# A change to a kernel

A Trainium2 kernel in raw Bass. Each change is traced through the code before it is run; then its result is given, and at the end why.

## The inputs

From the reference program:

~~~python
D_MODEL = 1024
BATCH = 1
SEQ = 1024
DEPTH = 1
GLA_HEADS = 4
GLA_DK = 64
GLA_DV = 128
GLA_GATE_RANK = 16
GLA_GATE_TAU = 16.0
GLA_CHUNK = 64
DIFF_HEADS = 4
DIFF_DH = 64
DIFF_DV = 2 * DIFF_DH
ROPE_THETA = 500000.0
ROPE_DIM = DIFF_DH // 4
Q_BLOCK = 128
NEG_INF = -1e30
GLA_QK_W = GLA_HEADS * GLA_DK
GLA_V_W = GLA_HEADS * GLA_DV
DIFF_QK_W = DIFF_HEADS * 2 * DIFF_DH
DIFF_V_W = DIFF_HEADS * DIFF_DV
IN_SIZES = (GLA_QK_W, GLA_QK_W, GLA_V_W, GLA_V_W, GLA_GATE_RANK,
            DIFF_QK_W, DIFF_QK_W, DIFF_V_W, D_MODEL, D_MODEL)
D_IN = sum(IN_SIZES)
N_GROUPS = 4
EXPERTS_PER_GROUP = 8
N_EXPERTS = N_GROUPS * EXPERTS_PER_GROUP
TOP_K = 2
D_EXPERT = 512
MOE_BLOCK = 128
NORM_EPS = 1e-6
N_MOD = 6
kernel_name = "hybrid_gla_diffattn_hmoe_block"
~~~

The reference program's inputs, by name, type and shape:

~~~text
x: float32 [1, 1024, 1024]
c: float32 [1, 1024]
positions: int32 [1, 1024]
ada_w: float32 [1, 1024, 6144]
ada_b: float32 [1, 6144]
norm1_g: float32 [1, 1024]
norm2_g: float32 [1, 1024]
w_in: float32 [1, 1024, 5136]
gla_alpha_up: float32 [1, 16, 256]
gla_alpha_b: float32 [1, 256]
gla_out_g: float32 [1, 128]
diff_q_g: float32 [1, 64]
diff_k_g: float32 [1, 64]
diff_lq1: float32 [1, 64]
diff_lk1: float32 [1, 64]
diff_lq2: float32 [1, 64]
diff_lk2: float32 [1, 64]
diff_out_g: float32 [1, 128]
w_branch_a: float32 [1, 512, 1024]
w_branch_b: float32 [1, 512, 1024]
w_out: float32 [1, 1024, 1024]
router_group_w: float32 [1, 1024, 4]
router_group_b: float32 [1, 4]
router_expert_w: float32 [1, 1024, 32]
router_expert_b: float32 [1, 32]
expert_w1: float32 [1, 32, 1024, 512]
expert_w3: float32 [1, 32, 1024, 512]
expert_w2: float32 [1, 32, 512, 1024]
~~~

## The kernel

This version passes the check below. Parts that the changes do not touch are left out, as marked.

~~~python
from contextlib import ExitStack
import numpy as np
import concourse.bass as bass
from concourse import mybir
ALU = mybir.AluOpType
ACT = mybir.ActivationFunctionType
AX = mybir.AxisListType
F32 = mybir.dt.float32
BF16 = mybir.dt.bfloat16
I32 = mybir.dt.int32
U32 = mybir.dt.uint32
ds = bass.ds
P = 128
T = 1024
D = 1024
NT = T // P
KT = D // P
NH = 4
DK = 64
# ... lines 20 to 42 left out
GROUPS = [r for r in range(NE) for _ in range(PARTS[r])]
# ... lines 44 to 82 left out
c_ld early_ld small_ld fills_done consts_done mask0 ada_ld0 ada_ld1 ada_ld2 ada_ld3 ada_done
cact_1 rows_tr mod1_ps mod1_done rope_step rope_arg rope_sin
lam_done
x_ld0 x_ld1 x_sq sd_ready rs_ready x_norm x_tr h_evd h_eva
w_ld proj_mm proj_free
# ... lines 88 to 103 left out
def build(nc, io, out):
    with ExitStack() as ctx:
# ... lines 106 to 109 left out
        x_ld, xh_ld = [s["x_ld0"], s["x_ld1"]], [s["xh_ld0"], s["xh_ld1"]]
# ... lines 111 to 114 left out
        xn_rows = nc.dram_tensor("xn_rows", [T, D], F32, kind="Internal").ap()
        wr_rows = nc.dram_tensor("wr_rows", [D, NR], F32, kind="Internal").ap()
        PS = ctx.enter_context(nc.psum_tensor("PS", [P, 8, 512], F32))
        def bank(b, n=1):
            return PS[:, b:b + n, :].rearrange("p b n -> p (b n)")
        R1 = sb("R1", [P, 12288])
        HT = sb("HT", [P, 8192])
# ... lines 122 to 124 left out
        WK = sb("WK", [P, 4096])
        ident = sb("ident", [P, P])
# ... lines 127 to 131 left out
        onesf = sb("onesf", [P, P])
# ... lines 133 to 142 left out
        cact = sb("cact", [P, 4, KT])
        S1 = sb("S1", [P, KT])
        A1 = sb("A1", [P, KT])
        S2 = sb("S2", [P, KT])
        A2 = sb("A2", [P, KT])
        gate = sb("gate", [P, 2, D])
        stat = sb("stat", [P, 4, 2])
        stat_sq = WK[0:NE, 2048:2048 + NE]
# ... lines 151 to 155 left out
        xstat = sso[:, 1, 0:2 * NT].rearrange("p (x t) -> p x t", x=2)
        dec = sb("dec", [P, NT * 4])
        dcur = sb("dcur", [P, 2, 4])
        iota_m, tie_c, bcols = dec, dcur[:, 0, 0:1], dec[:, 0:2 * KT]
# ... lines 160 to 215 left out
        before = R2[:, 6464:6528].bitcast(BF16)
# ... lines 217 to 220 left out
        ssqk = WK[:, 768:896]
        rqk = WK[:, 896:1024].rearrange("p (t c) -> p t c", t=NT)
# ... lines 223 to 226 left out
        hT = HT[:, :].rearrange("p (k t) -> p k t", k=KT)
        acc = R2[:, 0:6144].rearrange("p (g n) -> p g n", g=3)
        aw = [R4[:, 2048 * i:2048 * (i + 1)] for i in range(4)]
        wring = R3[:, :].rearrange("p (r k n) -> p r k n", r=2, k=KT)
        x_all = R1[:, 0:8192].rearrange("p (t n) -> p t n", t=NT)
        ropeb = WK[:, 0:768]
        junk = [WK[:, 2048 + 1024 * i:2048 + 1024 * (i + 1)] for i in range(2)]
# ... lines 234 to 238 left out
        attnT = [WK[:, 1024 * i:1024 * (i + 1)] for i in range(2)]
        oaT = R4[:, 0:4096].rearrange("p (h t) -> p h t", h=NH)
        obT = R4[:, 4096:8192].rearrange("p (h t) -> p h t", h=NH)
        alrT = WK[0:RANK + 1, 2048:3072]
        wr_shift = WK[:, 3072:3072 + KT * NR].rearrange("p (k n) -> p k n", k=KT)
# ... lines 244 to 249 left out
        gl = [WK[:, 0:2304], R4[:, 0:2304]]
# ... lines 251 to 259 left out
        hq = [[hT[:, 4 * k:4 * k + 4, 512 * h:512 * h + 512] for h in range(2)] for k in range(2)]
        T1, T2, T3, T4 = U[:, 1, 0:4, :], U[:, 1, 4:8, :], WK[:, 0:2048].rearrange("p (k t) -> p k t", k=4), hq[0][1]
        Sm = [R1[:, 512 * i:512 * (i + 1)] for i in range(4)]
        Smk = [x.rearrange("p (k n) -> p k n", k=4) for x in Sm]
        early = [[[WK[:, 2304 + 512 * half:2816 + 512 * half] for half in range(2)],
# ... lines 265 to 271 left out
        xn = [WK[:, 1024 * i:1024 * (i + 1)] for i in range(2)]
        h2T = [WK[:, 2048 + 1024 * i:3072 + 1024 * i].rearrange("p (k t) -> p k t", k=KT) for i in range(2)]
        ew = [HT[:, 0:4096], HT[:, 4096:8192], R3[:, 0:4096], R3[:, 4096:8192], R1[:, 4096:8192], R4[:, 0:4096],
              R1[:, 0:4096], R1[:, 8192:12288], R4[:, 4096:8192], WK[:, :]]
# ... lines 276 to 284 left out
        x_v = io["x"].rearrange("(t p) n -> t p n", p=P)
# ... lines 286 to 292 left out
        def wait_apart(e, *waits):
            values = [v if isinstance(v, int) else e.to_reg(v) for _, v in waits]
            e.wait_ge(s["consts_done"], 1)
            for (sem, _), v in zip(waits, values):
                e.wait_ge(sem, v)
        block = ctx.enter_context(nc.Block())
        @block.sync
        def _(sp_):
            e = sp_
            n_small = {"early_ld": 0, "small_ld": 0}
            def small(dst, src, loaded="small_ld"):
                n_small[loaded] += 1
# ... lines 305 to 316 stand in the diff
            for r, nm in ((16, "diff_q_g"), (17, "diff_k_g")):
                for c in range(2):
                    small(rows[r:r + 1, c * DK + ROPE:(c + 1) * DK], vec(nm)[:, ROPE:DK], "early_ld")
            small(rows[18:19, :], vec("gla_out_g"), "early_ld")
# ... lines 321 to 331 stand in the diff
            small(gpre[:, 1, :], io["diff_k_g"][0:ROPE].partition_broadcast(P))
            for j, nm in enumerate(("diff_lq1", "diff_lk1", "diff_lq2", "diff_lk2")):
                small(lq[:, j, :], io[nm].partition_broadcast(P))
            small(rbias[:, 0:NG], io["router_group_b"].partition_broadcast(P))
            small(rbias[:, NG:NR], io["router_expert_b"].partition_broadcast(P))
            small(wr[:, :, 0:NG], io["router_group_w"].rearrange("(p k) n -> p k n", p=P))
            small(wr[:, :, NG:NR], io["router_expert_w"].rearrange("(p k) n -> p k n", p=P))
            small(A2[:, :], io["norm2_g"].rearrange("(p k) -> p k", p=P))
            small(aup[0:RANK, :], io["gla_alpha_up"])
            small(aup[RANK:RANK + 1, :], vec("gla_alpha_b"))
            small(wlr, w_in_v[:, :, O_GLR:O_GLR + RANK])
            assert n_small == {"early_ld": N_EARLY, "small_ld": N_SMALL}
            e.wait_ge(s["w_ld"], 16)
            e.dma_start(wring[:, 1], w_in_v[:, :, O_DK:O_DK + HW]).then_inc(s["w_ld"], 16)
# ... lines 346 to 348 left out
            def load_section(n, off):
                e.wait_ge(s["w_ld"], 16 * n)
                e.wait_ge(s["proj_mm"], NT * (n - 1))
                e.dma_start(wring[:, n % 2], w_in_v[:, :, off:off + HW]).then_inc(s["w_ld"], 16)
# ... lines 353 to 373 left out
            e.wait_ge(s["proj_mm"], NT * 5)
            load_gates(0, 1, 0)
            load_branches(0, 1, 32)
            e.wait_ge(s["proj_mm"], NT * 6)
# ... lines 378 to 405 left out
            for u in range(2):
                e.dma_start(xh[u], x_v[u]).then_inc(xh_ld[u], 16)
# ... lines 408 to 414 left out
            with e.Fori(0, NT // 2 - 1) as i:
                for u in range(2):
# ... lines 417 to 419 left out
                    e.dma_start(xh[u], x_v[2 * i + u + 2]).then_inc(xh_ld[u], 16)
# ... lines 421 to 460 left out
        def _(e):
            e.memset(rows, 1.0)
            e.memset(aup, 0.0).then_inc(s["fills_done"], 1)
            e.memset(ident[:, :], 0.0)
# ... lines 465 to 467 left out
            e.memset(onesf[:, :], 1.0)
# ... lines 469 to 471 left out
            e.affine_select(out=ident[:, :], in_=ident[:, :], compare_op=ALU.not_equal, fill=1.0,
# ... lines 473 to 486 left out
            e.tensor_copy(identb[:, :], ident[:, :]).then_inc(s["mask0"], 1)
# ... lines 488 to 492 left out
            e.memset(WK[0:32, 2048:3072], 1.0).then_inc(s["alr_ones"], 1)
# ... lines 494 to 590 left out
                                         bass.IndirectOffsetOnAxis(tig[:, :], 0),
                                         bounds_check=T - 1, oob_is_err=False).then_inc(xg_ld[0], 16)
                    wait_apart(e, (s["m_y"], NB + j + 2), (s["sc_done"], 16 * (SEG_END[NB - 1] + j)))
                    e.indirect_dma_start(out, bass.IndirectOffsetOnAxis(tis[:, :], 0), yb[0], None,
                                         compute_op=ALU.add, bounds_check=T - 1, oob_is_err=False).then_inc(s["sc_done"], 16)
                    wait_apart(e, (s["sc_done"], 16 * (SEG_END[NB - 1] + j + 1)))
        @block.tensor
        def _(e):
            def mm(o, l, r, a=True, z=True):
                return nc.tensor.matmul(o, l, r, start=a, stop=z)
            e.wait_ge(s["early_ld"], 16 * N_EARLY)
            e.wait_ge(s["consts_done"], 1)
# ... lines 603 to 638 stand in the diff
            for j in range(KT):
                mm(bank(0)[:, j:j + 1], acc[:, 1, 1024 + j:2048:KT], onesf[:, 0:1])
            for j in range(KT):
                last = mm(bank(0)[:, 8 + j:9 + j], acc[:, 2, j:1024:KT], onesf[:, 0:1])
            last.then_inc(s["mods_ps"], 1)
            def glr(half):
                for k in range(KT):
                    last = mm(bank(1 + 2 * half)[0:RANK, :], wlr[:, k, :], hT[:, k, half * 512:(half + 1) * 512],
                              k == 0, k == KT - 1)
                last.then_inc(s["glr_mm"], 1)
            e.wait_ge(s["proj_free"], 4 + 2 * NT)
            glr(0)
            e.wait_ge(s["gates_done"], 1)
            for t in range(NT):
# ... lines 653 to 656 left out
                for h in range(2 * NH):
                    last = nc.tensor.transpose(bank(4 + 2 * (t % 2) + h // NH)[:, (h % NH) * P:(h % NH + 1) * P],
                                               U[:, h // NH, t, (h % NH) * P:(h % NH + 1) * P], ident[:, :])
# ... lines 660 to 662 left out
            def section_tile(n, i, k0=0, k1=KT):
                if k0 == 0:
                    e.wait_ge(s["w_ld"], 16 * (n + 1))
                    e.wait_ge(s["proj_free"], 4 + n * NT + i)
                for k in range(k0, k1):
                    last = mm(bank(7), hT[:, k, i * P:(i + 1) * P], wring[:, n % 2, k, :], k == 0, k == KT - 1)
                if k1 == KT:
                    last.then_inc(s["proj_mm"], 1)
            def attend(h, n, values_in=None):
# ... lines 672 to 686 left out
                def turn(i):
                    e.wait_ge(s["att_a"], h * NT + i + 3)
                    e.wait_ge(s["aT_done"], h * NT + i + 1)
                    for j in range(i + 1):
                        last = nc.tensor.transpose(bank(4 + j // 4)[:, (j % 4) * P:(j % 4 + 1) * P],
                                                   attn[i % 2][:, j * P:(j + 1) * P], ident[:, :])
                    last.then_inc(s["att_tr"], 1)
                def weigh(i):
                    e.wait_ge(s["aT_done"], h * NT + i + 2)
                    e.wait_ge(s["att_o_done"], h * NT + i + 2)
                    if values_in is not None:
                        e.wait_ge(s["proj_free"], values_in + i)
# ... lines 699 to 705 left out
                section_tile(n, 0, 0, KT // 2)
                scores(1)
                section_tile(n, 0, KT // 2, KT)
                turn(0)
                for i in range(1, NT - 1):
                    scores(i + 1)
                    section_tile(n, i)
# ... lines 713 to 715 left out
                section_tile(n, NT - 1, 0, KT - tail)
                turn(NT - 1)
                weigh(NT - 2)
                if tail:
                    section_tile(n, NT - 1, KT - tail, KT)
# ... lines 721 to 724 left out
            for k in range(KT):
                last = mm(bank(7)[:, 0:NR], onesf[:, :], wr_shift[:, k, :], k == 0, k == KT - 1)
# ... lines 727 to 733 left out
            def early_gate(f, x, half, b):
                e.wait_ge(gw_ld[1 - f], 32)
                for k in range(KT):
                    last = mm(bank(b), gw[1 - f][:, 8 * x + k, :], hT[:, k, ds(half * 512, 512)], k == 0, k == KT - 1)
# ... lines 738 to 740 left out
            e.wait_ge(s["proj_free"], 4 + 6 * NT)
            early_gate(1, 1, 0, 7)
            def turn_ob(t):
# ... lines 744 to 746 left out
                for h in range(NH):
                    last = nc.tensor.transpose(bank(4 + t % 2)[:, h * P:(h + 1) * P], o_att[:, h, t, :], ident[:, :])
# ... lines 749 to 785 left out
            def gla_first(t, u):
                e.wait_ge(s["gla_in"], t + 1)
                e.wait_ge(s["gla_qkT"], t + 1)
                for x in range(4):
                    src = (qin, kin)[x // 2][u][:, (x % 2) * P:(x % 2 + 1) * P]
                    last = nc.tensor.transpose(bank(0)[:, x * P:(x + 1) * P], src, ident[:, :])
# ... lines 792 to 843 left out
            def turn_oa(t):
# ... lines 845 to 847 left out
                for h in range(NH):
                    last = nc.tensor.transpose(bank(4 * (t % 2))[:, h * P:(h + 1) * P],
                                               U[:, 2, t, h * P:(h + 1) * P], ident[:, :])
# ... lines 851 to 867 left out
            def gate_pair(i, u):
# ... lines 869 to 887 left out
                for half in range(2):
                    tok = slice(half * 512, (half + 1) * 512)
# ... lines 890 to 913 left out
            def turn_x1(t, u, half):
                e.wait_ge(s["x1_ready"], 2 * t + half + 1)
                e.wait_ge(s["h2_evd" if half else "h2_eva"], t + 1)
                for k in range(4 * half, 4 * half + 4):
                    last = nc.tensor.transpose(bank(4 + half)[:, (k % 4) * P:(k % 4 + 1) * P],
                                               xh[u][:, k * P:(k + 1) * P], ident[:, :])
# ... lines 920 to 938 left out
            def fixed_ranks(t0, t1):
                e.wait_ge(s["mask0"], 7)
                for x in range(2):
                    o = bank(7)[:, 32 * x + 4 * t0:32 * x + 4 * t1]
                    mm(o, before, choice_b[:, t0:t1, 0:NE:EPG], True, False)
                    last = mm(o, onesb, prior_b[:, t0:t1, 0:NE:EPG], False, x == 0)
                    if x == 1:
                        last = mm(o, onesb[0:1, :], off_b[0:1, 4 * t0:4 * t1], False, True)
                last.then_inc(s["rt_sums_mm"], 1)
            def first_slots(x, b, t0, t1):
                for t in range(t0, t1):
# ... lines 950 to 979 left out
            mm(bank(6)[:, 0:96], onesf[0:NE, :], row3.rearrange("p x e -> p (x e)"))
            mm(bank(6)[0:NE, 128:129], earl, extra)
            mm(bank(6)[:, 96:128], kmat, onehot_e).then_inc(s["rt_sums_mm"], 1)
            def rows_in(n, u, k):
# ... lines 984 to 986 left out
                for j in range(KT):
                    last = nc.tensor.transpose(bank(j // 4)[:, (j % 4) * P:(j % 4 + 1) * P],
                                               xg[u][:, j * P:(j + 1) * P], ident[:, :])
# ... lines 990 to 1003 left out
            def turn_hh(n):
                e.wait_ge(s["m_hh"], n + 2)
                e.wait_ge(s["m_hhT"], n + 1)
                for j in range(4):
                    last = nc.tensor.transpose(bank(4)[:, j * P:(j + 1) * P], hh[:, j * P:(j + 1) * P], ident[:, :])
# ... lines 1009 to 1021 left out
            def slot_tables(k):
# ... lines 1023 to 1025 left out
                if k == 1:
                    last = mm(bank(5)[:, 448:448 + MAXOV + 1], onesf[0:NE, :], ovf_oh[:, 0:MAXOV + 1])
                last.then_inc(s["rt_sums_mm"], 1)
            def shifted_slots():
                e.wait_ge(s["tab_done"], 4)
                e.wait_ge(s["ovf_ready"], 1)
                for x in range(3):
                    last = mm(bank(5)[0:P - G * (x + 1), 96 + x * NB:96 + (x + 1) * NB], ident[:, G * (x + 1):P], tab_gap[:, 0:NB])
# ... lines 1034 to 1069 left out
                    for half in range(2):
                        for k in range(4):
                            last = mm(bank(6 + half), hhT[:, k, :], ew_down[2][:, k, half * 512:(half + 1) * 512], k == 0, k == 3)
                    last.then_inc(s["m2_mm"], 1)
        @block.scalar
        def _(e):
            def act(o, i, f, **kw):
                return nc.scalar.activation(o, i, f, **kw)
            for sem, n in ((s["h_eva"], 2), (s["proj_free"], 4), (s["exp_done"], 1), (s["aT_done"], 1), (s["gla_qkT"], 1),
                           (s["gla_o_done"], 1), (s["h2_eva"], 1), (s["m_eva"], 1), (s["m_hhT"], 1), (s["scores_ready"], 1),
                           (s["m2_mm"], 1)):
                e.sem_inc(sem, n)
# ... lines 1082 to 1124 stand in the diff
            act(sincos[:, 0].rearrange("p t f -> p (t f)"), ang[:, 3, :], ACT.Sin)
            act(sincos[:, 1].rearrange("p t f -> p (t f)"), ang[:, 2, :], ACT.Sin).then_inc(s["rope_sin"], 1)
            for t in range(4, NT):
                section_tile(t)
            for t in range(NT):
                e.wait_ge(s["proj_mm"], NT + t + 1)
                act(U[:, 1, t, :], bank(t % 4), ACT.Copy).then_inc(s["proj_free"], 1)
                e.wait_ge(s["proj_free"], 4 + NT + t + 1)
                e.wait_ge(s["qk_sum"], t + 1)
                act(junk[t % 2].rearrange("p (x n) -> p x n", x=2), U[:, 0:2, t, :], ACT.Square).then_inc(s["qk_sq"], 1)
                e.wait_ge(s["qk_sum"], t + 3)
                act(ssqk[:, 16 * t:16 * t + 16], ssqk[:, 16 * t:16 * t + 16], ACT.Sqrt, scale=1.0 / DK,
                    bias=EPS).then_inc(s["sd_ready"], 1)
# ... lines 1138 to 1146 left out
            for t in range(NT):
                e.wait_ge(s["qk_tr"], t + 1)
                act(qT[:, :, t * P:(t + 1) * P], bank(4 + 2 * (t % 2)).rearrange("p (h t) -> p h t", h=NH),
                    ACT.Copy, scale=gcols[:, 16:17]).then_inc(s["qT_done"], 1)
# ... lines 1151 to 1153 left out
            def attend(h, between):
                def exps(i):
                    e.wait_ge(s["nmax_ready"], h * NT + i + 1)
                    e.wait_ge(s["att_a"], h * NT + i + 1)
                    for c in range(2):
                        last = act(E[:, i % 2, c, 0:(i + 1) * P], bank(2 * c, 2)[:, 0:(i + 1) * P], ACT.Exp,
                                   scale=DK ** -0.5, bias=att_nm[:, i % 2, c:c + 1],
                                   accum_out=att_sum[:, i % 2, c:c + 1])
# ... lines 1162 to 1170 left out
            def section_read(n, i, dst):
                e.wait_ge(s["proj_mm"], n * NT + i + 1)
                act(dst, bank(7), ACT.Copy).then_inc(s["proj_free"], 1)
            def ob_square(h, i, unused):
                return act(unused[:, DV * i:DV * (i + 1)], qT[:, ds(h, 1), i * P:(i + 1) * P].rearrange("p o d -> p (o d)"),
                           ACT.Square, accum_out=sso[:, 0, ds(h * NT + i, 1)])
# ... lines 1177 to 1189 left out
            act(sso[:, 0, :], sso[:, 0, :], ACT.Sqrt, scale=1.0 / DV, bias=EPS).then_inc(s["sd_ready"], 1)
# ... lines 1191 to 1193 left out
            act(sp, sp, ACT.Exp, scale=-1.0).then_inc(s["z_step"], 1)
# ... lines 1195 to 1201 left out
            for t in range(NT):
                e.wait_ge(s["ob_tr"], t + 1)
                act(obT[:, :, t * P:(t + 1) * P], bank(4 + t % 2).rearrange("p (h t) -> p h t", h=NH),
                    ACT.Copy, scale=gcols[:, 19:20]).then_inc(s["obT_done"], 1)
# ... lines 1206 to 1211 left out
            act(R2[:, 4096:6144], bank(0, 4), ACT.Exp, scale=-1.0).then_inc(s["eb_done"], 1)
# ... lines 1213 to 1224 left out
            def oa_square(t, u):
                wait_apart(e, (s["gla_o_done"], t + 2), (s["oa_sum"], t + 1))
                act(oa2[u], U[:, 2, t, :], ACT.Square).then_inc(s["oa_sq"], 1)
# ... lines 1228 to 1230 left out
            with e.Fori(0, 2) as i:
                for u in range(2):
                    gla_read(2 * i + u + 1, 1 - u)
                    early_sigmoid(2 * i + u + 4, (WK[:, ds(2304 + 512 * i, 512)], R2[:, ds(512 * i, 512)])[u], 7)
                    gla_out(2 * i + u)
                    oa_square(2 * i + u, u)
            def gate_silu(t0, n):
                act(U[:, 0, ds(t0, n)], U[:, 0, ds(t0, n)], ACT.Silu).then_inc(s["oa_silu"], 1)
# ... lines 1239 to 1251 left out
            act(sso[:, 1, :], sso[:, 1, :], ACT.Sqrt, scale=1.0 / DV, bias=EPS).then_inc(s["sd_ready"], 1)
            for t in range(NT):
                e.wait_ge(s["oa_tr"], t + 1)
                act(oaT[:, :, t * P:(t + 1) * P], bank(4 * (t % 2)).rearrange("p (h t) -> p h t", h=NH),
                    ACT.Copy, scale=gcols[:, 18:19]).then_inc(s["oaT_done"], 1)
# ... lines 1257 to 1263 left out
            def x1_square(t, u, half):
                c = slice(half * 512, (half + 1) * 512)
                e.wait_ge(s["x1_ready"], 2 * t + half + 1)
                act(xn[u][:, c], xh[u][:, c], ACT.Square, accum_out=stat[:, 2 * half, u:u + 1]).then_inc(s["x1_sq"], 1)
            def x1_norm(t, u):
                e.wait_ge(s["x1_sq"], 2 * t + 2)
                e.wait_ge(s["x1_rs"], 2 * t + 1)
                act(stat[:, 3, u:u + 1], stat[:, 2, u:u + 1], ACT.Sqrt, scale=1.0 / D, bias=stat[:, 1, u:u + 1]).then_inc(s["x1_sd"], 1)
                e.wait_ge(s["x1_rs"], 2 * t + 2)
                act(xn[u][:, 512:D].rearrange("p (k q) -> p q k", k=4), xh[u].rearrange("p (q k) -> p q k", k=KT)[:, :, 4:KT],
                    ACT.Copy, scale=stat[:, 2, u:u + 1]).then_inc(s["xn2_ready"], 1)
# ... lines 1275 to 1297 left out
            def rows_read(n, u):
                e.wait_ge(s["m_tr"], n + 3)
                for k in range(4):
                    last = act(xT[u][:, 4 + k, :], bank(1)[:, k * P:(k + 1) * P], ACT.Identity,
                               scale=A2[:, 4 + k:5 + k], bias=S2[:, 4 + k:5 + k])
# ... lines 1303 to 1328 left out
        def _(e):
            v = nc.vector
            def tt(o, a, b, op):
                return v.tensor_tensor(o, a, b, op)
            def tsc(o, a, c1, op0, c2=None, op1=None):
                if op1 is None:
                    return v.tensor_scalar(o, a, c1, None, op0)
                return v.tensor_scalar(o, a, c1, c2, op0, op1)
            def stt(o, a, c, b, op0, op1):
                return v.scalar_tensor_tensor(out=o, in0=a, scalar=c, in1=b, op0=op0, op1=op1)
            def spread(a, shape):
                return a.to_broadcast(shape)
            for sem, n in ((s["qk_sum"], 2), (s["att_a"], 2), (s["att_o"], 2), (s["att_tr"], 2), (s["att_o_done"], 2),
                           (s["oa_sum"], 2), (s["gla_sc"], 2), (s["gla_o"], 2), (s["gla_out_state"], 1),
                           (s["g_free"], 4), (s["mo_gated"], 4), (s["h2_evd"], 1), (s["rt_mm"], 2),
                           (s["rt_done"], 1), (s["m_tr"], 2), (s["m_evd"], 1), (s["m_hh"], 1), (s["m2_tr"], 1),
                           (s["m_y"], 1), (xn_st[0], 16), (xn_st[1], 16)):
                e.sem_inc(sem, n)
            e.wait_ge(s["cact_1"], 1)
            tsc(cact[:, 2, :], cact[:, 1, :], 1.0, ALU.add).then_inc(s["cact_1"], 1)
            e.wait_ge(s["cact_1"], 2)
            v.reciprocal(cact[:, 1, :], cact[:, 2, :]).then_inc(s["cact_1"], 1)
# ... lines 1351 to 1360 stand in the diff
            ada(0, 1)
            e.wait_ge(s["rows_tr"], 1)
            v.tensor_copy(gcols[:, 0:19], bank(0)[:, 0:19])
            tsc(gcols[:, 19:20], bank(0)[:, 19:20], 1.0 - LAMBDA_INIT, ALU.mult)
            v.tensor_copy(bcols[:, 0:KT], bank(0)[:, 20:20 + KT])
# ... lines 1366 to 1396 stand in the diff
                                              scale=1.0, scalar=0.0, op0=ALU.mult, op1=ALU.add,
                                              accum_out=lam[:, j:j + 1])
            last.then_inc(s["lam_done"], 1)
            n_rope = [0]
            def rope(ins):
                n_rope[0] += 1
                ins.then_inc(s["rope_step"], 1)
                e.wait_ge(s["rope_step"], n_rope[0])
            def wrapped(x, tmp):
                for op, lim, turn in ((ALU.is_gt, PI, -2 * np.pi), (ALU.is_lt, -PI, 2 * np.pi)):
                    rope(tsc(tmp, x, lim, op, float(turn), ALU.mult))
                    rope(tt(x, x, tmp, ALU.add))
                rope(tsc(x, x, PI, ALU.min, -PI, ALU.max))
            rope(v.tensor_copy(posf[:, :], pos[:, :]))
            angv = ang[:, 0, :].rearrange("p (t f) -> p t f", f=HALF)
            for f in range(HALF):
                last = tsc(angv[:, :, f], posf[:, :], INV_FREQ[f], ALU.mult)
            rope(last)
            rope(tsc(angi, ang[:, 0, :], float(1 / (2 * np.pi)), ALU.mult))
            rope(v.tensor_copy(ang[:, 1, :], angi))
            rope(stt(ang[:, 2, :], ang[:, 1, :], -TWO_PI_HI, ang[:, 0, :], ALU.mult, ALU.add))
            rope(stt(ang[:, 2, :], ang[:, 1, :], -TWO_PI_LO, ang[:, 2, :], ALU.mult, ALU.add))
            wrapped(ang[:, 2, :], ang[:, 1, :])
# ... lines 1420 to 1428 stand in the diff
            tsc(lam[:, 4:5], lam[:, 5:6], -LAMBDA_INIT, ALU.add).then_inc(s["lam_done"], 1)
            for j in range(4, KT):
                ada(1, j)
            for j in range(KT):
                ada(2, j)
            e.wait_ge(s["rope_sin"], 1)
            pre = ropeb[:, 0:256]
            x1, x2 = (pre.rearrange("p (c d) -> p c d", d=ROPE)[:, :, HALF * j:HALF * (j + 1)] for j in range(2))
            prod = [ropeb[:, 256 + 128 * j:384 + 128 * j].rearrange("p (c d) -> p c d", d=HALF) for j in range(4)]
            by_x = [ropeb[:, 256 + 128 * j:384 + 128 * j].rearrange("p (x c d) -> p x c d", x=2, d=HALF) for j in range(4)]
            def rope_tile(t, u):
# ... lines 1440 to 1448 stand in the diff
                tt(pre.rearrange("p (x h d) -> p x h d", x=2, h=8),
                   qk[:, :, :, 0:ROPE],
                   spread(gpre[:, :, :].rearrange("p x (o d) -> p x o d", o=1), [P, 2, 8, ROPE]), ALU.mult).then_inc(s["rope_in"], 1)
                e.wait_ge(s["rope_in"], t + 1)
                cos, sin = (spread(sincos[:, j, t, :].rearrange("p (o f) -> p o f", o=1), [P, 16, HALF]) for j in range(2))
                for o, a, b in zip(prod, (x1, x2, x2, x1), (cos, sin, cos, sin)):
                    last = tt(o, a, b, ALU.mult)
                last.then_inc(s["rope_prod"], 1)
                e.wait_ge(s["rope_prod"], t + 1)
                tt(qk[:, :, :, 0:HALF], by_x[0], by_x[1], ALU.subtract)
                tt(qk[:, :, :, HALF:ROPE], by_x[2], by_x[3], ALU.add).then_inc(s["rope_done"], 1)
            with e.Fori(0, NT // 2) as i:
# ... lines 1461 to 1464 left out
            stt(A2[:, :], bank(0)[:, KT:2 * KT], 1.0, A2[:, :], ALU.add, ALU.mult).then_inc(s["mods_col"], 1)
# ... lines 1466 to 1479 left out
            with e.Fori(0, NH) as h:
# ... lines 1481 to 1485 left out
                def combine(i):
# ... lines 1487 to 1489 left out
                    v.reciprocal(att_rc[:, i % 2, 0:2], att_sum[:, i % 2, :]).then_inc(s["att_r"], 1)
                    e.wait_ge(s["att_r"], h * NT + i + 1)
                    stt(att_rc[:, i % 2, 2:3], att_rc[:, i % 2, 1:2], att_sum[:, i % 2, 0:1], lam[:, 4:5],
# ... lines 1493 to 1495 left out
                    stt(attn[i % 2][:, 0:n], E[:, i % 2, 1, 0:n], att_rc[:, i % 2, 2:3], E[:, i % 2, 0, 0:n],
                        ALU.mult, ALU.add).then_inc(s["att_a"], 1)
                def finish(i):
                    e.wait_ge(s["att_o"], h * NT + i + 3)
                    tsc(qT[:, ds(h, 1), i * P:(i + 1) * P].rearrange("p o d -> p (o d)"), bank(6)[:, 0:DV], att_rc[:, i % 2, 0:1], ALU.mult).then_inc(s["att_o_done"], 1)
                row_max(0)
                for i in range(NT):
                    if i + 1 < NT:
                        row_max(i + 1)
                    combine(i)
                    if i >= 1:
                        finish(i - 1)
# ... lines 1508 to 1516 stand in the diff
            e.wait_ge(s["z_step"], 4)
            stt(sp, bank(0, 4), 0.0, sp, ALU.min, ALU.subtract).then_inc(s["g_done"], 1)
            e.wait_ge(s["dec_done"], 1)
            e.wait_ge(s["gla_zero"], 1)
            def gla_scale(t, u, first=False):
                e.wait_ge(s["gla_sc"], t + 1)
                if first:
                    e.wait_ge(s["eb_done"], 2)
                stt(qin[u], U[:, 1, t, 0:256], DK ** -0.5, EB[:, t, :], ALU.mult, ALU.mult)
                if first:
                    e.wait_ge(s["eb_done"], 3)
                tt(kin[u], U[:, 1, t, 256:512], ENB[:, t, :], ALU.mult)
# ... lines 1529 to 1531 left out
            def gla_state(t, u):
# ... lines 1533 to 1536 left out
                for pr in range(2):
                    last = stt(S_mid[u][:, pr, :], S_in[u][:, pr, :], dcur[:, u, 2 * pr:2 * pr + 1],
# ... lines 1539 to 1542 left out
                for pr in range(2):
                    last = stt(S_in[1 - u][:, pr, :], S_mid[u][:, pr, :], dcur[:, u, 2 * pr + 1:2 * pr + 2],
# ... lines 1545 to 1558 left out
                gla_state(t, u)
                gla_mask(t, u)
            gla_scale(0, 0, True)
            gla_tile(0, 0)
            gla_tile(1, 1)
            oa_sums(0, 0)
            with e.Fori(1, NT // 2 - 1) as i:
                for u in range(2):
                    gla_tile(2 * i + u, u)
                    oa_sums(2 * i + u - 1, 1 - u)
            gla_scale(NT - 1, 1)
            for t in (NT - 2, NT - 1):
                gla_state(t, t % 2)
# ... lines 1572 to 1580 stand in the diff
                    o = U[:, 2, t, hd * DV:(hd + 1) * DV]
                    last = stt(o, o, sso[:, 1, t * NH + hd:t * NH + hd + 1], U[:, 0, t, hd * DV:(hd + 1) * DV], ALU.mult, ALU.mult)
                last.then_inc(s["oa_norm"], 1)
            tt(T1, hq[0][1], hq[0][0], ALU.subtract).then_inc(s["st_t"], 1)
            tt(T3, hq[1][1], hq[0][1], ALU.subtract).then_inc(s["st_t"], 1)
            def weight_sums(i, u):
                j = 2 * i + u - 2
                w = gw[u].rearrange("p k n -> p (k n)")
                w11, w12, w21, w22 = (w[:, 512 * x:512 * x + 512] for x in range(4))
                e.wait_ge(gw_ld[u], 64 * i + 32)
                tt(Sm[0], w21, w22, ALU.add).then_inc(s["st_s"], 1)
                tt(Sm[2], w11, w21, ALU.subtract).then_inc(s["st_s"], 1)
# ... lines 1593 to 1656 left out
            def first_max(x, n, m, eq):
                rt(v.tensor_reduce(m, x, AX.X, ALU.max))
                rt(stt(eq, x, m, iota_m[:, 0:n], ALU.is_equal, ALU.mult))
                rt(v.tensor_reduce(sel_id, eq, AX.X, ALU.min))
            rt(tsc(iota_m[:, :], iota_e[:, :], -float(NE), ALU.add))
            rt(tt(stat_sq, tie_e[0:NE, :], ident[0:NE, 0:NE], ALU.mult))
            rt(v.tensor_reduce(tie_c[0:NE, :], stat_sq, AX.X, ALU.add))
            def residual(t, half):
                u = t % 2
                c = slice(half * 512, (half + 1) * 512)
# ... lines 1667 to 1677 left out
            def mean_square(t):
                u = t % 2
                e.wait_ge(s["x1_sq"], 2 * t + 1)
                tsc(stat[:, 1, u:u + 1], stat[:, 0, u:u + 1], 1.0 / D, ALU.mult, EPS, ALU.add).then_inc(s["x1_rs"], 1)
            def normalised(t):
                u = t % 2
                e.wait_ge(s["x1_sd"], t + 1)
                v.reciprocal(stat[:, 2, u:u + 1], stat[:, 3, u:u + 1]).then_inc(s["x1_rs"], 1)
# ... lines 1686 to 1688 left out
            def choose(t):
                e.wait_ge(s["rt_mm"], t + 3)
                lg, le = logits[:, t, 0:NG], logits[:, t, NG:NR]
                c = slice(t, t + 1)
                stt(logits[:, t, :], bank(6)[:, 0:NR], stat[:, 2, t % 2:t % 2 + 1], rbias[:, :], ALU.mult, ALU.add).then_inc(s["rt_done"], 1)
# ... lines 1694 to 1700 left out
                rt(stt(le, oh1[:, t, :], 2 * NEG, le, ALU.mult, ALU.add))
                first_max(le, NE, m2[:, c], sel)
                rt(stt(choice_b[:, t, :], iota_m[:, :], sel_id, oh1[:, t, :], ALU.is_equal, ALU.add))
# ... lines 1704 to 1708 left out
            def first_ids(t0, t1):
                c = slice(t0, t1)
                rt(stt(in_cap[:, c], fixed_rank[:, c], float(FCAP), choice_b[:, c, 0:NE:EPG], ALU.is_lt, ALU.mult))
                rt(stt(f_slot[:, c], fixed_off[:, c], 1.0, in_cap[:, c], ALU.add, ALU.mult))
                rt(v.tensor_reduce(r0[:, c], f_slot[:, c], AX.X, ALU.add))
            def first_onehot(x, t0, t1):
                c = slice(t0, t1)
                rt(tsc(r1[:, x, c], r0[:, c], -float(P * x), ALU.add))
                return tt(d1f[:, x, c], spread(r1[:, x, c].rearrange("p (t o) -> p t o", o=1), [P, t1 - t0, P]),
                          spread(slot1.rearrange("p (o n) -> p o n", o=1), [P, t1 - t0, P]), ALU.is_equal)
# ... lines 1719 to 1744 left out
            def first_table(x0, n):
# ... lines 1746 to 1749 left out
                rt(stt(a, tk[:, 0:n, 1], float(P), a, ALU.mult, ALU.add))
                rt(stt(tk2[:, 0:n], a, 0.0, pad1[:, x0:x0 + n], ALU.is_equal, ALU.mult))
                stt(tab_tok[:, x0:x0 + n], tk2[:, 0:n], -1.0, a, ALU.add, ALU.add).then_inc(s["tab_done"], 1)
# ... lines 1753 to 1758 left out
            rt(stt(key_r, bank(5)[0:NE, 256:288], float(NE), tie_e[0:NE, :], ALU.mult, ALU.add))
            rt(stt(key_c, bank(5)[0:NE, 288:289], float(NE), tie_c[0:NE, :], ALU.mult, ALU.add))
# ... lines 1761 to 1768 left out
            rt(stt(base, order, float(FCAP // G), bend, ALU.mult, ALU.subtract))
            rt(tsc(base, base, float(G), ALU.mult))
            rt(tsc(cap, order, float(R_MID), ALU.is_ge))
            rt(stt(cap, order, float(R_LOW), cap, ALU.is_ge, ALU.add))
            rt(stt(cap, order, float(R_TOP), cap, ALU.is_ge, ALU.subtract))
# ... lines 1774 to 1783 left out
            tsc(row3[:, 0, :], ident[0:NE, 0:NE], cap, ALU.mult)
            tsc(row3[:, 1, :], ident[0:NE, 0:NE], base, ALU.mult)
            stt(row3[:, 2, :], ident[0:NE, 0:NE], dl, late, ALU.mult, ALU.add).then_inc(s["slots_in"], 1)
# ... lines 1787 to 1803 left out
            def shares():
                e.wait_ge(s["rt_exp"], 1)
                rt(v.tensor_reduce(gsum, rt_gd, AX.X, ALU.add))
                rt(v.reciprocal(p_top, gsum))
                e.wait_ge(s["rt_exp"], 2)
                rt(tsc(gsum, rt_d[:, 1, :], 1.0, ALU.add))
                rt(v.reciprocal(gsum, gsum))
# ... lines 1811 to 1813 left out
            def onehots(k):
                c = slice(k * NT, (k + 1) * NT)
# ... lines 1816 to 1820 left out
                rt(stt(past_n[:, c], past_n[:, c], -float(P), dest[:, c], ALU.mult, ALU.add))
# ... lines 1822 to 1829 left out
            def tables():
# ... lines 1831 to 1833 left out
                rt(stt(tok_pad, tok1, 0.0, pad1[:, NFB:NBLK], ALU.is_equal, ALU.mult))
                rt(stt(tab_gap[:, NFB:NBLK], tok_pad, -1.0, tok1, ALU.add, ALU.add))
# ... lines 1836 to 1857 left out
            def weighted(n, u):
# ... lines 1859 to 1861 left out
                stt(yb[u], bank(6, 2), tab_w[:, TURN[n]:TURN[n] + 1], gate[:, 1, :], ALU.mult, ALU.mult).then_inc(s["m_y"], 1)
# ... lines 1863 to 1881 left out
            with e.If(n_ov > 0):
                with e.Fori(0, n_ov) as j:
# ... lines 1884 to 1889 left out
                    stt(yb[0], bank(6, 2), wt[:, 0:1], gate[:, 1, :], ALU.mult, ALU.mult).then_inc(s["m_y"], 1)
# ... lines 1891 to 1894 left out
def kernel(**inputs):
# ... lines 1896 to 1899 left out
    for name in _INS:
        a = np.ascontiguousarray(inputs[name])[0]
        arrays[f"in_{name}"] = a
        io[name] = nc.dram_tensor(f"in_{name}", a.shape, mybir.dt.from_np(a.dtype), kind="ExternalInput").ap()
    out = nc.dram_tensor("out_rows", (T + PAD, D), F32, kind="ExternalOutput").ap()
    build(nc, io, out)
    r = run_bass_kernel_spmd(nc, [arrays], core_ids=[0])
    return r.results[0]["out_rows"][:T].reshape(1, T, D)
~~~

## The check

Each version is built for the chip and then run in the instruction-level simulator with its race detector on. The run must end, and the outputs must be finite and agree with the reference within bounds. A version can fail by a data race, a semaphore race, a deadlock, NaN or inf, wrong values, a read of memory that it has not written, or a refusal by the build. The simulator fills memory that was never written with NaN and refuses most reads of bytes that still belong to an earlier tile.

## Change 1, to the kernel above

~~~diff
--- before.py
+++ after.py
@@ -305,12 +305,12 @@
                 e.dma_start(dst, src, allow_slow_non_contiguous=True).then_inc(s[loaded], 16)
             def load_ada(g, j, dynamic):
                 if dynamic or g * KT + j >= 4:
-                    e.wait_ge(s["ada_done"], g * KT + j - 3)
+                    e.wait_ge(s["ada_done"], g * KT + j - 3 + (1 if dynamic else 0))
                 e.dma_start(aw[j % 4], ada_v[:, j, ds(g * 2048, 2048)]).then_inc(ada_ld[j % 4], 16)
             e.dma_start(cact[:, 0, :], io["c"].rearrange("(p j) -> p j", j=KT)).then_inc(s["c_ld"], 16)
-            def load_x(g):
-                e.dma_start(x_all[:, 4 * g:4 * g + 4, :],
-                            x_v[4 * g:4 * g + 4].rearrange("t p n -> p t n")).then_inc(x_ld[g], 16)
+            def load_x(t0, n, ld):
+                e.dma_start(x_all[:, t0:t0 + n, :],
+                            x_v[t0:t0 + n].rearrange("t p n -> p t n")).then_inc(ld, 16)
             load_ada(0, 0, False)
             e.wait_ge(s["fills_done"], 1)
             small(rows[0:8, :], io["norm1_g"].rearrange("(k p) -> k p", p=P), "early_ld")
@@ -321,11 +321,13 @@
             small(rows[19:20, :], vec("diff_out_g"), "early_ld")
             small(rows[20:36, :], io["ada_b"][0:2048].rearrange("(f p) -> f p", p=P), "early_ld")
             load_ada(0, 1, False)
-            load_x(0)
+            load_x(0, 2, x_ld[0])
             for j in range(2, KT):
                 load_ada(0, j, False)
             e.dma_start(wring[:, 0], w_in_v[:, :, O_DQ:O_DQ + HW]).then_inc(s["w_ld"], 16)
-            load_x(1)
+            load_x(2, 2, x_ld[1])
+            e.wait_ge(x_ld[0], 16)
+            load_x(4, 4, x_ld[0])
             small(acc[0:1, 1:3, :], vec("ada_b")[:, 2048:6144].rearrange("a (g n) -> a g n", g=2))
             small(pos[:, :], io["positions"].rearrange("(t p) -> p t", p=P))
             small(gpre[:, 0, :], io["diff_q_g"][0:ROPE].partition_broadcast(P))
@@ -603,36 +605,51 @@
             nc.tensor.transpose(bank(0)[:, 0:36], rows, ident[0:36, 0:36]).then_inc(s["rows_tr"], 1)
             def turn_x(t):
                 e.wait_ge(s["x_norm"], t + 1)
-                e.wait_ge(s["h_eva"], t + 1 + t // 4)
+                e.wait_ge(s["h_eva"], t + t // 2)
                 for k in range(KT):
                     last = nc.tensor.transpose(bank(4 + 2 * (t % 2) + k // 4)[:, (k % 4) * P:(k % 4 + 1) * P],
                                                x_all[:, t, k * P:(k + 1) * P], ident[:, :])
                 last.then_inc(s["x_tr"], 1)
-            for t in range(4):
-                turn_x(t)
-            e.wait_ge(s["ada_done"], KT)
-            for j in range(2 * KT):
-                last = mm(bank(1)[:, j:j + 1], acc[:, 0, j * P:(j + 1) * P], onesf[:, 0:1])
-            last.then_inc(s["mod1_ps"], 1)
+            def keep_warm(n):
+                for _ in range(n):
+                    mm(bank(3)[:, 0:P], ident[:, :], ident[:, :])
+            turn_x(0)
+            turn_x(1)
+            for j, n in ((5, 8), (6, 8), (7, 4)):
+                e.wait_ge(s["ada_done"], j)
+                keep_warm(n)
+            for half in range(2):
+                e.wait_ge(s["ada_done"], KT + half)
+                for j in range(KT * half, KT * half + KT):
+                    last = mm(bank(1)[:, j:j + 1], acc[:, 0, j * P:(j + 1) * P], onesf[:, 0:1])
+                last.then_inc(s["mod1_ps"], 1)
+            keep_warm(4)
             def project(n, t):
                 e.wait_ge(s["proj_free"], n * NT + t + 1)
                 for k in range(KT):
                     last = mm(bank(t % 4), hT[:, k, t * P:(t + 1) * P], wring[:, n % 2, k, :], k == 0, k == KT - 1)
                 last.then_inc(s["proj_mm"], 1)
             e.wait_ge(s["w_ld"], 16)
-            for t in range(NT):
-                if t % 4 == 0:
-                    e.wait_ge(s["h_evd"], 1 + t // 4)
-                    e.wait_ge(s["h_eva"], 7 + 5 * (t // 4))
+            e.wait_ge(s["proj_free"], 1)
+            for k in range(KT):
+                e.wait_ge(s["h_evd"], min(k, 4) + 1)
+                if k == 5:
+                    e.wait_ge(s["h_eva"], 5)
+                last = mm(bank(0), hT[:, k, 0:P], wring[:, 0, k, :], k == 0, k == KT - 1)
+            last.then_inc(s["proj_mm"], 1)
+            for t in range(1, NT):
+                if t < 4:
+                    turn_x(2 * t)
+                    turn_x(2 * t + 1)
+                if t % 2 == 0:
+                    e.wait_ge(s["h_evd"], 5 + 5 * (t // 2))
+                    e.wait_ge(s["h_eva"], 5 + 3 * (t // 2))
                 project(0, t)
-                if t in (1, 2):
-                    turn_x(2 * t + 2)
-                    turn_x(2 * t + 3)
             e.wait_ge(s["small_ld"], 16 * N_SMALL)
             e.wait_ge(s["w_ld"], 32)
             for t in range(NT):
                 project(1, t)
-            e.wait_ge(s["ada_done"], 3 * KT)
+            e.wait_ge(s["ada_done"], 3 * KT + 1)
             for b, (g, o) in enumerate(((1, 0), (1, 512), (2, 1024), (2, 1536))):
                 mm(bank(4 + b), onesf[:, :], acc[:, g, o:o + 512])
             e.wait_ge(s["proj_free"], NT + NT + 1)
@@ -1082,43 +1099,50 @@
             e.wait_ge(s["c_ld"], 16)
             act(cact[:, 1, :], cact[:, 0, :], ACT.Exp, scale=-1.0).then_inc(s["cact_1"], 1)
             def squares(g):
-                e.wait_ge(x_ld[g], 16)
-                if g == 1:
-                    e.wait_ge(s["x_sq"], 1)
-                for j in range(4):
-                    t = 4 * g + j
-                    last = act(WK[:, 1024 * j:1024 * (j + 1)], x_all[:, t, :], ACT.Square, accum_out=xstat[:, 0, t:t + 1])
+                e.wait_ge(x_ld[g % 2] if g < 2 else x_ld[0], 16 if g < 2 else 32)
+                for t in range(2 * g, 2 * g + 2):
+                    last = act(WK[:, 1024 * (t % 4):1024 * (t % 4 + 1)], x_all[:, t, :], ACT.Square, accum_out=xstat[:, 0, t:t + 1])
                 last.then_inc(s["x_sq"], 1)
                 e.wait_ge(s["x_sq"], g + 1)
-                act(xstat[:, 1, 4 * g:4 * g + 4], xstat[:, 0, 4 * g:4 * g + 4], ACT.Sqrt, scale=1.0 / D,
+                act(xstat[:, 1, 2 * g:2 * g + 2], xstat[:, 0, 2 * g:2 * g + 2], ACT.Sqrt, scale=1.0 / D,
                     bias=EPS).then_inc(s["sd_ready"], 1)
             def h_raw(t):
                 e.wait_ge(s["x_tr"], t + 1)
                 act(hT[:, :, t * P:(t + 1) * P], bank(4 + 2 * (t % 2), 2).rearrange("p (k q) -> p k q", k=KT),
                     ACT.Copy).then_inc(s["h_eva"], 1)
-            def h_scaled(half):
-                e.wait_ge(s["h_eva"], 6 + 5 * half)
-                c = slice(half * 512, (half + 1) * 512)
+            def h_scaled(g):
+                e.wait_ge(s["h_eva"], 4 + 3 * g)
+                c = slice(g * 256, (g + 1) * 256)
                 for k in range(5, KT):
                     last = act(hT[:, k, c], hT[:, k, c], ACT.Identity, scale=A1[:, k:k + 1], bias=S1[:, k:k + 1])
                 last.then_inc(s["h_eva"], 1)
             squares(0)
             e.wait_ge(s["rs_ready"], 1)
-            for t in range(4):
+            for t in range(2):
                 act(x_all[:, t, :], x_all[:, t, :], ACT.Copy, scale=xstat[:, 0, t:t + 1]).then_inc(s["x_norm"], 1)
-            for t in range(4):
-                h_raw(t)
+            h_raw(0)
+            h_raw(1)
             e.wait_ge(s["mod1_done"], 2)
             h_scaled(0)
             squares(1)
-            for t in range(4, NT):
-                h_raw(t)
+            h_raw(2)
+            h_raw(3)
             h_scaled(1)
+            squares(2)
+            squares(3)
             def section_tile(t):
                 e.wait_ge(s["proj_mm"], t + 1)
                 act(U[:, 0, t, :], bank(t % 4), ACT.Copy).then_inc(s["proj_free"], 1)
-            for t in range(4):
-                section_tile(t)
+            section_tile(0)
+            h_raw(4)
+            h_raw(5)
+            section_tile(1)
+            h_scaled(2)
+            section_tile(2)
+            h_raw(6)
+            h_raw(7)
+            h_scaled(3)
+            section_tile(3)
             e.wait_ge(s["lam_done"], 1)
             act(lam[:, 2:4], lam[:, 0:2], ACT.Exp).then_inc(s["lam_done"], 1)
             e.wait_ge(s["rope_arg"], 1)
@@ -1351,10 +1375,12 @@
             e.wait_ge(s["cact_1"], 3)
             tt(cact[:, 3, :], cact[:, 0, :], cact[:, 1, :], ALU.mult).then_inc(s["cact_1"], 1)
             def ada(g, j):
-                n = g * KT + j
+                n = g * KT + j + (1 if g > 0 else 0)
                 e.wait_ge(ada_ld[j % 4], 16 * (2 * g + j // 4 + 1))
                 e.wait_ge(s["ada_done"], n)
-                stt(acc[:, g, :], aw[j % 4], cact[:, 3, j:j + 1], acc[:, g, :], ALU.mult, ALU.add).then_inc(s["ada_done"], 1)
+                for half in range(2) if n == KT - 1 else (slice(0, 2048),):
+                    c = slice(1024 * half, 1024 * half + 1024) if n == KT - 1 else half
+                    stt(acc[:, g, c], aw[j % 4][:, c], cact[:, 3, j:j + 1], acc[:, g, c], ALU.mult, ALU.add).then_inc(s["ada_done"], 1)
             e.wait_ge(s["cact_1"], 4)
             e.wait_ge(ada_ld[0], 16)
             tsc(acc[:, 0, :], aw[0], cact[:, 3, 0:1], ALU.mult).then_inc(s["ada_done"], 1)
@@ -1366,31 +1392,35 @@
             tsc(bcols[:, KT:2 * KT], bank(0)[:, 20 + KT:36], 1.0, ALU.add).then_inc(s["rows_tr"], 1)
             def x_roots(g):
                 e.wait_ge(s["sd_ready"], g + 1)
-                v.reciprocal(xstat[:, 0, 4 * g:4 * g + 4], xstat[:, 1, 4 * g:4 * g + 4]).then_inc(s["rs_ready"], 1)
+                v.reciprocal(xstat[:, 0, 2 * g:2 * g + 2], xstat[:, 1, 2 * g:2 * g + 2]).then_inc(s["rs_ready"], 1)
             v.memset(acc[:, 1:3, :], 0.0)
             ada(0, 2)
-            ada(0, 3)
             x_roots(0)
-            for j in range(4, KT):
+            for j in range(3, KT):
                 ada(0, j)
             e.wait_ge(s["mod1_ps"], 1)
             e.wait_ge(s["rows_tr"], 2)
             tt(S1[:, :], bank(1)[:, 0:KT], bcols[:, 0:KT], ALU.add)
+            e.wait_ge(s["mod1_ps"], 2)
             tt(A1[:, :], bank(1)[:, KT:2 * KT], bcols[:, KT:2 * KT], ALU.add).then_inc(s["mod1_done"], 1)
             e.wait_ge(s["mod1_done"], 1)
             tt(A1[:, :], A1[:, :], gcols[:, 0:KT], ALU.mult).then_inc(s["mod1_done"], 1)
             e.wait_ge(s["mod1_done"], 2)
-            def h_scaled(half):
-                e.wait_ge(s["h_eva"], 6 + 5 * half)
-                c = slice(half * 512, (half + 1) * 512)
+            def h_scaled(g):
+                e.wait_ge(s["h_eva"], 4 + 3 * g)
+                c = slice(g * 256, (g + 1) * 256)
                 for k in range(5):
-                    last = tsc(hT[:, k, c], hT[:, k, c], A1[:, k:k + 1], ALU.mult, S1[:, k:k + 1], ALU.add)
-                last.then_inc(s["h_evd"], 1)
+                    tsc(hT[:, k, c], hT[:, k, c], A1[:, k:k + 1], ALU.mult, S1[:, k:k + 1], ALU.add).then_inc(s["h_evd"], 1)
+            def x_scaled(g):
+                x_roots(g)
+                e.wait_ge(s["rs_ready"], g + 1)
+                for t in range(2 * g, 2 * g + 2):
+                    tsc(x_all[:, t, :], x_all[:, t, :], xstat[:, 0, t:t + 1], ALU.mult).then_inc(s["x_norm"], 1)
             h_scaled(0)
-            x_roots(1)
-            e.wait_ge(s["rs_ready"], 2)
-            for t in range(4, NT):
-                tsc(x_all[:, t, :], x_all[:, t, :], xstat[:, 0, t:t + 1], ALU.mult).then_inc(s["x_norm"], 1)
+            x_scaled(1)
+            h_scaled(1)
+            x_scaled(2)
+            x_scaled(3)
             e.wait_ge(s["small_ld"], 16 * N_SMALL)
             for j in range(2):
                 last = v.tensor_tensor_reduce(out=junk[1][:, j * DK:(j + 1) * DK], in0=lq[:, 2 * j, :], in1=lq[:, 2 * j + 1, :],
@@ -1420,9 +1450,10 @@
             rope(tsc(ang[:, 3, :], ang[:, 2, :], float(np.pi / 2), ALU.add))
             wrapped(ang[:, 3, :], ang[:, 1, :])
             e.sem_inc(s["rope_arg"], 1)
+            h_scaled(2)
             for j in range(4):
                 ada(1, j)
-            h_scaled(1)
+            h_scaled(3)
             e.wait_ge(s["lam_done"], 2)
             tt(lam[:, 5:6], lam[:, 3:4], lam[:, 2:3], ALU.subtract).then_inc(s["lam_done"], 1)
             e.wait_ge(s["lam_done"], 3)
@@ -1440,9 +1471,9 @@
                 e.wait_ge(s["qk_sq"], t + 1)
                 v.tensor_reduce(ssqk[:, ds(t * 16, 16)], junk[u].rearrange("p (c d) -> p c d", d=DK),
                                 AX.X, ALU.add).then_inc(s["qk_sum"], 1)
-                e.wait_ge(s["sd_ready"], t + 3)
+                e.wait_ge(s["sd_ready"], t + 5)
                 v.reciprocal(rqk[:, t, :], ssqk[:, ds(t * 16, 16)]).then_inc(s["rs_ready"], 1)
-                e.wait_ge(s["rs_ready"], t + 3)
+                e.wait_ge(s["rs_ready"], t + 5)
                 qk = U[:, 0:2, t, :].rearrange("p x (c d) -> p x c d", d=DK)
                 tt(qk, qk, spread(rqk[:, t, :].rearrange("p (x c o) -> p x c o", x=2, o=1), [P, 2, 8, DK]), ALU.mult).then_inc(s["qk_scaled"], 1)
                 e.wait_ge(s["qk_scaled"], t + 1)
@@ -1508,9 +1539,9 @@
                 finish(NT - 1)
             e.wait_ge(s["proj_free"], 4 + 6 * NT)
             v.tensor_copy(U[:, 2], gv_tmp).then_inc(s["gv_moved"], 1)
-            e.wait_ge(s["sd_ready"], NT + 3)
+            e.wait_ge(s["sd_ready"], NT + 5)
             v.reciprocal(sso[:, 0, :], sso[:, 0, :]).then_inc(s["rs_ready"], 1)
-            e.wait_ge(s["rs_ready"], NT + 3)
+            e.wait_ge(s["rs_ready"], NT + 5)
             rs = sso[:, 0, :].rearrange("p (h t o) -> p h t o", h=NH, o=1)
             for t in range(NT):
                 tt(o_att[:, :, t, :], o_att[:, :, t, :], spread(rs[:, :, t, :], [P, NH, DV]), ALU.mult).then_inc(s["ob_norm"], 1)
@@ -1572,9 +1603,9 @@
                 gla_mask(t, t % 2)
                 oa_sums(t - 1, 1 - t % 2)
             oa_sums(NT - 1, 1)
-            e.wait_ge(s["sd_ready"], NT + 4)
+            e.wait_ge(s["sd_ready"], NT + 6)
             v.reciprocal(sso[:, 1, :], sso[:, 1, :]).then_inc(s["rs_ready"], 1)
-            e.wait_ge(s["rs_ready"], NT + 4)
+            e.wait_ge(s["rs_ready"], NT + 6)
             e.wait_ge(s["oa_silu"], 3)
             for t in range(NT):
                 for hd in range(NH):
~~~

### Trace

1. The diff, hunk by hunk.
 - SP: the dynamic `load_ada` wait rises by 1; `load_x` splits into 2+2+4 tiles, the third reusing `x_ld[0]`.
 - PE: `turn_x` waits become `t + t // 2`; new `keep_warm` writes bank 3; the mod1 matmuls into bank 1 split into two halves, each incrementing `mod1_ps`; tile 0 is projected with per-k waits; turns interleave with projections; `ada_done` becomes 3*KT+1.
 - ACT: `squares`, `h_raw` and `h_scaled` work on tile pairs, with WK junk slots `t % 4`.
 - DVE: `ada(0,7)` is split in two; S1 is read after `mod1_ps` 1 and A1 after 2; `h_scaled` increments per k; `x_scaled` is new; `h_scaled(2)` and `h_scaled(3)` sit around `ada(1, j)`.
 - DVE later: `sd_ready` and `rs_ready` constants rise by 2.

2. x loads. The first load takes `x_ld[0]` to 16. SP executes `e.wait_ge(x_ld[0], 16)` before `load_x(4, 4, x_ld[0])`, so two in-flight DMAs never share the semaphore. `squares(0)` waits for 16, `squares(1)` for `x_ld[1]` 16, `squares(2)` and `squares(3)` for 32. All counts match.

3. ada counts. Group 0 now gives 9 increments: `ada(0,0)` to `ada(0,6)` give 1 to 7, and the halves of `ada(0,7)` give 8 and 9. For g=1, j=0, n = 9, which matches. The last, g=2, j=7, has n = 24 and increments to 25 = 3*KT+1. For buffer reuse, `load_ada(1,0)` waits for 6, while slot 0 was freed at 5 by `ada(0,4)`. `load_ada(1,3)` waits for 9, exactly the second half of `ada(0,7)`. `load_ada(1,4)` waits for 10, which is `ada(1,0)`. The half-0 matmuls read acc columns 0..1023 after 8, the half-1 matmuls 1024..2047 after 9. The data dependencies hold.

4. h_eva values. It starts at 2. `h_raw` 0 and 1 give 3 and 4, and `h_scaled(0)` waits for 4 and gives 5. `h_raw` 2 and 3 give 6 and 7, then 8; the next pair gives 9 and 10, then 11; the last gives 12 and 13, then 14. `turn_x` waits are 0, 1, 3, 4, 6, 7, 9, 10 for t = 0..7. Turn 2 needs bank 4 after `h_raw(0)` (3), turn 4 after `h_raw(2)` (6), turn 7 after `h_raw(5)` (10). Each is met exactly.

5. h_evd and projection. DVE gives 5 per pair. Tile 0 waits 1..5 over k=0..4, then `h_eva` 5 at k=5, after ACT's `h_scaled(0)`. Tiles 2, 4 and 6 wait for `h_evd` 10, 15, 20 and `h_eva` 8, 11, 14. All agree with step 4.

6. Can the interleave deadlock? PE's turn 6 needs `h_raw(4)`, which follows ACT's `section_tile(0)` (`proj_mm` 1, already given) and turn 4. ACT's `section_tile(2)` needs project(0,2), which precedes turn 6 on PE. ACT's `section_tile(3)` needs project(0,3), after turn 7, whose wait of 10 is met by `h_raw(5)`. DVE's `x_scaled(2)` needs `sd_ready` 3 from `squares(2)`, which runs after ACT's `h_scaled(1)` and does not depend on DVE's later work. project(0,4) needs `proj_free` 5, from `section_tile(0)`, and `h_evd` 15 from DVE's `h_scaled(2)`, which stands behind the rope arithmetic and `small_ld`. Neither of those needs project(0,4). No cycle appears.

7. WK junk. `squares(2)` rewrites WK 0..2047 from `squares(0)`, whose completion ACT awaited through `x_sq` 1. DVE's lambda product writes `junk[1]`, WK from 3072, after `x_roots(3)` saw `sd_ready` 4, which follows `squares(3)`. That is ordered.

8. x_norm. ACT gives 1 and 2, DVE gives 3..8. DVE's first `x_scaled` comes after its `h_scaled(0)`, which waited for `h_eva` 4, so both ACT increments have already fired. Turn 0's wait cannot be met by DVE's increments.

9. Shifted constants. x now uses four `sd_ready` and four `rs_ready` counts instead of two, so t+3 becomes t+5 and NT+3, NT+4 become NT+5, NT+6. The printed waits all moved; waits in the left-out lines cannot be checked.

10. Warm-up matmuls. They write `bank(3)[:, 0:P]` with fp32 operands from ident, after `consts_done`. The first reader of bank 3 is ACT's `section_tile(3)`, after project(0,3) on the same PE queue. Bank 0 was read by DVE for gcols and bcols before `rows_tr` 2, and tile 0 overwrites it only after `h_evd` 1, later on DVE. Both close.

11. mod1 halves and bank 1. PE issues columns 0..7 into bank 1, increments `mod1_ps` to 1, executes `e.wait_ge(s["ada_done"], KT + half)` with value 9, then writes columns 8..15 of the same bank. DVE finishes the second half of `ada(0,7)`, raising `ada_done` to 9, then waits for `mod1_ps` 1 and runs `tt(S1[:, :], bank(1)[:, 0:KT], ...)`.
   Question: does anything hold PE's second group until the S1 read ends? PE's only wait there is `ada_done` 9, which DVE gives before S1. Does anything hold S1 until the second group ends? `e.wait_ge(s["mod1_ps"], 2)` comes after S1 and guards only A1. `rows_tr` 2 is DVE's own earlier work. So the two are unordered.

12. Does disjointness in columns save it? Both touch bank 1 on all 128 partitions. The Trainium skill's PSUM page says a TensorE write and a VectorE read in one bank and quadrant collide even at disjoint columns, that the hardware does not arbitrate, and that guarding must be by bank. Before the change all sixteen columns preceded the single `mod1_ps` increment that the S1 read awaited, so bank 1 was quiet. Now `ada_done` 9 can release PE's second group just when DVE reaches S1, so the overlap is the likely schedule. The A1 read waits for 2 and is safe.

13. Forecast. Counts, buffer reuse and progress all close; no wrong value or uninitialised read follows from the printed lines. The one open fault is the S1 read of bank 1 beside PE's second mod1 group, an unordered PSUM bank conflict between PE and DVE. The remaining doubt is whether the detector judges PSUM by bank or only by bytes.

Verdict before the run: it fails with a data race (chance of passing: 27 in 100).

### Result

The version failed with a data race.

~~~text
PsumBankConflict: PSUM bank conflict (core 0): DVE READ(PS) and the earlier PE WRITE(PS) both use PSUM bank 1, partitions 0-31, and nothing orders them: the earlier instruction is PE instruction #53 and engine DVE is only synchronized with PE instructions through #45.
Prior Instruction I-2297 :  PE Matmult out=[dt.float32@PS_set+527:[[4096, 128], [1, 1]]] in=[dt.float32@onesf_set:[[128, 128], [1, 1]], dt.float32@R2_set+1920:[[8192, 128], [1, 128]]] start_tensor_calc=True stop_tensor_calc=True tile_size=(128, 128) tile_position=(0, 0)  update:S[mod1_ps]++1
Current Instruction I-8370 : DVE TensorTensor wait:S[rows_tr]>=2 out=[dt.float32@S1_set:[[8, 128], [1, 8]]] in=[dt.float32@PS_set+512:[[4096, 128], [1, 8]], dt.float32@dec_set:[[32, 128], [1, 8]]] op=AluOpType.add 
~~~

## Trying a fix

Steps 11 and 12 found it. PE instruction #53, PS_set+527, is column 15 of bank 1, which carries the second `mod1_ps` increment; DVE's I-8370 reads columns 0 to 7 into S1, synchronized through #45 only. A repair needs an extra wait or separate banks; a separate bank keeps the early S1 read.

~~~diff
--- before.py
+++ after.py
@@ -622,5 +622,5 @@
                 e.wait_ge(s["ada_done"], KT + half)
                 for j in range(KT * half, KT * half + KT):
-                    last = mm(bank(1)[:, j:j + 1], acc[:, 0, j * P:(j + 1) * P], onesf[:, 0:1])
+                    last = mm(bank(1 + half)[:, j:j + 1], acc[:, 0, j * P:(j + 1) * P], onesf[:, 0:1])
                 last.then_inc(s["mod1_ps"], 1)
             keep_warm(4)
@@ -1403,5 +1403,5 @@
             tt(S1[:, :], bank(1)[:, 0:KT], bcols[:, 0:KT], ALU.add)
             e.wait_ge(s["mod1_ps"], 2)
-            tt(A1[:, :], bank(1)[:, KT:2 * KT], bcols[:, KT:2 * KT], ALU.add).then_inc(s["mod1_done"], 1)
+            tt(A1[:, :], bank(2)[:, KT:2 * KT], bcols[:, KT:2 * KT], ALU.add).then_inc(s["mod1_done"], 1)
             e.wait_ge(s["mod1_done"], 1)
             tt(A1[:, :], A1[:, :], gcols[:, 0:KT], ALU.mult).then_inc(s["mod1_done"], 1)
~~~

The second group writes bank 2 while S1 reads bank 1, and A1 reads bank 2 only after `mod1_ps` 2. `project(0, 1)` and `project(0, 2)` reuse those banks after tile 0's `h_evd` wait, which follows both reads. The warm-up stays in bank 3, and no count changes. The remaining risk is a second fault in the new pair schedule or in a left-out line using shared WK or R1 storage. Chance of passing: 86 in 100.

The patched version passed the check.

The run confirms that the patch cures the fault: the S1 read and the second mod1 group no longer share a bank. It adds no wait, keeps the early S1 read and gives up only bank 2's idleness until `project(0, 2)`. The other place to mend was the wait: `mod1_ps` 2 before S1 would also order the pair, at the cost of that early read. The patched version was not run on a chip.

## Why change 1 failed

The rule comes from the Trainium skill's PSUM page: accesses by two engines must be ordered by bank and quadrant, not by column. In the passing kernel PE issued all sixteen mod1 matmuls before the single `mod1_ps` increment that DVE awaited ahead of S1, so no write to bank 1 was left beside the read.

On a chip the fault shows when the two overlap: the page measures `PSUM_COLLISION` and wrong reads even at disjoint columns.

The trace in hindsight. The forecast was right. Step 11 decided it, and step 12 supplied the bank rule.

Step 3 assumes that the group 1 loads call `load_ada` with `dynamic` set; those calls are in left-out lines. Step 9 says itself that unprinted waits stay unchecked.

The message settles step 13's doubt: the detector judges PSUM by bank. The patched version passed with the other edits of the change in place, so the check raised nothing against the interleave, junk reuse and shifted counts of steps 4 to 9.

To carry over. When one group of matmuls into a PSUM bank is split so that another engine can read the first part early, check that the later part's writes to the same bank and quadrant are ordered against the early read, or put the later part in another bank. Disjoint columns do not separate them.
